# A change to a kernel

A Trainium2 kernel in Tile for eight cores. Each change is traced through the code before it is run; then its result is given, and at the end why.

## The inputs

From the reference program:

~~~python
D_MODEL = 1024
BATCH = 1
SEQ = 4096
DEPTH = 1
N_META = 16
LRU_WIDTH = 1024
LRU_HEADS = 8
LRU_BLOCK = LRU_WIDTH // LRU_HEADS
CONV_WIDTH = 4
LRU_C = 8.0
RET_HEADS = 8
RET_QK_DIM = 64
RET_V_DIM = 128
RET_QK_WIDTH = RET_HEADS * RET_QK_DIM
RET_WIDTH = RET_HEADS * RET_V_DIM
CHUNK = 128
ROPE_BASE = 10000.0
MIX_WIDTH = LRU_WIDTH + RET_WIDTH
SPLIT_SIZES = (LRU_WIDTH, LRU_WIDTH, RET_QK_WIDTH, RET_QK_WIDTH, RET_WIDTH, RET_WIDTH)
IN_WIDTH = sum(SPLIT_SIZES)
EPS = 1e-6
kernel_name = 'hymba_style_rglru_retention_hybrid'
_first_inputs = setup_float32
_narrow_inputs = setup_float32
~~~

The reference program's inputs, by name, type and shape, before any split over the cores:

~~~text
x: bfloat16 [1, 4096, 1024]
meta_tokens: bfloat16 [16, 1024]
norm_gain: bfloat16 [1, 1024]
w_in: bfloat16 [1, 1024, 5120]
conv_w: bfloat16 [1, 4, 1024]
conv_b: bfloat16 [1, 1024]
w_rg: bfloat16 [1, 8, 128, 128]
b_rg: bfloat16 [1, 1024]
w_ig: bfloat16 [1, 8, 128, 128]
b_ig: bfloat16 [1, 1024]
lru_lambda: bfloat16 [1, 1024]
ret_norm_gain: bfloat16 [1, 1024]
w_out: bfloat16 [1, 2048, 1024]
final_norm_gain: bfloat16 [1024]
~~~

## The kernel

This version passes the check below. Parts that the changes do not touch are left out, as marked.

~~~python
import numpy as np
import ml_dtypes
import concourse.bass as bass
import concourse.tile as tile
from concourse import mybir
from concourse.kernels.custom_comms.operand import get_peer_info
from concourse.libnrt import PhysicalAddress, logical_to_physical_core_id
F32 = mybir.dt.float32
BF = mybir.dt.bfloat16
ACT = mybir.ActivationFunctionType
ALU = mybir.AluOpType
GROUPS = [list(range(8))]
NT = 528
PRE = 16
EPS = 1e-6
SET_EXP = "exp_and_others"
SET_LN = "natural_log_exp_and_others"
SET_SQRT = "sqrt_and_others"
SET_SILU = "silu_and_others"
C_LX, C_LG, C_Q, C_K, C_V, C_RG = 0, 1024, 2048, 2560, 3072, 4096
def input_shard_spec():
    return {}
def _tables():
# ... lines 24 to 69 left out
    return cb, cs, cf, wd.astype(ml_dtypes.bfloat16)
def _peer0(arm):
    base = arm.logical - arm.logical % 8
    return PhysicalAddress.from_phys(
        logical_to_physical_core_id(base, arm.node_id_4), node_id=arm.node_id_4
    )
def kernel(tc: tile.TileContext, ins: dict, outs: list) -> None:
    nc = tc.nc
    PE, DVE, SC, PL, SP = nc.tensor, nc.vector, nc.scalar, nc.gpsimd, nc.sync
# ... lines 79 to 86 left out
    with ExitStack() as es:
# ... lines 88 to 90 left out
        drp = es.enter_context(tc.tile_pool(name="drp", bufs=1, space=bass.MemoryType.DRAM))
# ... lines 92 to 95 left out
        pid = SP.partition_id()
        cb = cst.tile([128, 4096], BF, name="cb")
        ident = cst.tile([128, 128], BF, name="ident")
        maskb = cb[:].rearrange("p (n j a c) -> p n a j c", n=4, j=4, a=2)
        cs = cst.tile([128, 2, NT], BF, name="cs")
        cf = cst.tile([128, 251], F32, name="cf")
# ... lines 102 to 108 left out
        xs = big.tile([128, 4, 1024], BF, name="xs")
        fg = cst.tile([128, 1024], BF, name="fg")
        wd = big.tile([128, 28, 128], BF, name="wd")
        with tc.sbuf_pool(name="st", bufs=1) as st:
            warm = st.tile([128, 512], BF, name="warm")
            DVE.memset(warm[:], 0.0)
            wps = psB.tile([128, 512], F32, name="wps", tag="B")
            for n in range(13):
                PE.matmul(wps[:], warm[:, 0:128], warm[:], start=True, stop=True)
            vrowN = st.tile([8, 128], BF, name="vrowN")
            vrowA = cst.tile([72, 128], BF, name="vrowA")
            xp = st.tile([128, 128], BF, name="xp")
            mt = st.tile([128, 128], BF, name="mt")
            def vload(eng, dst, nm):
                eng.dma_start(out=dst, in_=ins[nm][0, :].rearrange("(t c) -> t c", c=128))
            def load_x(eng, reg, c):
                eng.dma_start(out=xs[:, c, :], in_=x[0, bass.ds(reg * 512 + c * 128, 128), :])
# ... lines 126 to 140 left out
            for n, nm in ((0, "conv_b"), (3, "lru_lambda"), (1, "b_rg"), (2, "b_ig"), (4, "ret_norm_gain")):
                vload(PL, vrowA[32 + n * 8 : 40 + n * 8, :], nm)
            def put_w(t, col, parts=1):
                n = 512 // parts
                for b in range(parts):
                    SP.dma_start(
                        out=t[:, :, b * n : (b + 1) * n],
                        in_=w_in[0, :, col + b * n : col + (b + 1) * n].rearrange("(k p) c -> p k c", p=128),
                    )
            def load_w(col, name, parts=1, hold=False):
                t = wp.tile([128, 8, 512], BF, name=name, tag="w")
                if not hold:
                    put_w(t, col, parts)
                return t
            w_lx = [load_w(C_LX, "wlx0", 2)]
            w_k = load_w(C_K, "wk")
            wg = big.tile([128, 2, 8, 128], BF, name="wg")
# ... lines 158 to 171 left out
            for e in range(2):
                for hf in range(2):
                    t = wp.tile([128, 8, 512], BF, name=f"wo{e}{hf}", tag="w")
# ... lines 175 to 181 left out
            vec = cst.tile([128, 10, 8], F32, name="vec")
            cw = [vec[:, n, :] for n in range(4)]
            convb, lam, rgain, gain = vec[:, 4, :], vec[:, 7, :], vec[:, 8, :], vec[:, 9, :]
            hb = cst.tile([128, 2, 8], F32, name="hb")
            uT = big.tile([128, 8, NT], BF, name="uT")
            xpre = st.tile([128, 128], BF, name="xpre")
            ss = st.tile([128, 5], F32, name="ss")
            rs = st.tile([128, 5], F32, name="rs")
            def sumsq(c, eng):
                src, w = (xs[:, c], 1024) if c < 4 else (xpre[:], 128)
                junk = st.tile([128, 1024], BF, name=f"junk{eng}")
                if eng == 0:
                    SC.activation(junk[:, 0:w], src, ACT.Square, accum_out=ss[:, c : c + 1])
                else:
                    DVE.scalar_tensor_tensor(
                        junk[:, 0:w], src, 1.0, src, ALU.mult, ALU.mult, accum_out=ss[:, c : c + 1]
                    )
            def rstd(c0, c1, src=None):
                SC.activation(
                    rs[:, c0:c1], ss[:, c0:c1] if src is None else src, ACT.Ln, scale=1.0 / 1024, bias=EPS
                )
                SC.activation(rs[:, c0:c1], rs[:, c0:c1], ACT.Exp, scale=-0.5)
            dg = st.tile([128, 5, 128], BF, name="dg")
            tps = {}
            def warmup(n):
                for _ in range(n):
                    PE.matmul(wps[:], warm[:, 0:128], warm[:], start=True, stop=True)
            def diag(c):
                DVE.tensor_scalar(dg[:, c, :], ident[:], rs[:, c : c + 1], None, ALU.mult)
            def norm_t(c):
                for b in range(2):
                    tp = psB.tile([128, 4, 128], F32, name="tp", tag="B")
                    for k in range(4):
                        f = b * 512 + k * 128
                        PE.matmul(
                            tp[:, k, :], xs[:, c, f : f + 128], dg[:, c, :], start=True, stop=True,
                            skip_group_check=True,
                        )
                    tps[c, b] = tp
            def norm_e(c, b, eng):
# ... lines 222 to 229 left out
                else:
                    for k in range(4):
                        SC.activation(
                            uT[:, b * 4 + k, c0 : c0 + 128], tps[c, b][:, k, :], ACT.Copy,
                            scale=gain[:, b * 4 + k : b * 4 + k + 1],
                        )
            order = tc.manual_schedule(engines={mybir.EngineType.Activation})
            order.__enter__()
            with tc.manual_schedule(engines={mybir.EngineType.DVE}):
# ... lines 239 to 241 left out
                vps = psA.tile([128, 80], BF, name="vps", tag="A")
                PE.transpose(vps[:, 0:8], vrowN[:], ident[:8, :8])
                warmup(2)
                diag(0)
# ... lines 246 to 250 left out
                norm_t(1)
                DVE.tensor_scalar(xpre[:], xp[:], nflg, None, ALU.mult)
                DVE.scalar_tensor_tensor(xpre[:], mt[:], flg, xpre[:], ALU.mult, ALU.add)
                sumsq(4, 1)
                rsp = psA.tile([128, 1], F32, name="rsp", tag="A")
                PE.matmul(rsp[:], rowsum, ss[:, 4:5], start=True, stop=True)
                warmup(3)
                norm_e(0, 0, 1)
                rstd(4, 5, rsp[:])
                diag(4)
                tpp = psA.tile([128, 128], F32, name="tpp", tag="A")
                PE.matmul(tpp[:], xpre[:], dg[:, 4, :], start=True, stop=True)
                warmup(2)
                norm_e(1, 0, 0)
# ... lines 265 to 282 left out
        kT = big.tile([128, 4, NT], BF, name="kT")
        qT = big.tile([128, 4, 512], BF, name="qT")
        vv = [big.tile([128, 1024], BF, name=f"v{c}") for c in range(4)]
        vm = big.tile([16, 1024], BF, name="vm")
        kt = [big.tile([128, 512], BF, name=f"kt{c}") for c in range(4)]
        ktm = big.tile([16, 512], BF, name="ktm")
        Tc = [big.tile([128, 4, 128], BF, name=f"Tc{c}") for c in range(4)]
        Sall = big.tile([128, 8, 512], BF, name="Sall")
        Sloc = big.tile([128, 512], BF, name="Sloc")
        Ub = [big.tile([128, 4, 128], BF, name=f"Ub{c}") for c in range(4)]
        Lall = big.tile([128, 8, 16], F32, name="Lall")
        Lloc = big.tile([128, 8, 2], F32, name="Lloc")
        hin = big.tile([128, 8], F32, name="hin")
        h15 = big.tile([128, 8], F32, name="h15")
        lq = es.enter_context(tc.sbuf_pool(name="lq", bufs=1))
        a_all = lq.tile([128, 8, NT], F32, name="a_all", tag="at")
        a_t = [a_all[:, j, :] for j in range(8)]
        ti = [lq.tile([128, NT], BF, name=f"ti{j}") for j in range(8)]
        xc = [lq.tile([128, NT], BF, name=f"xc{j}") for j in range(8)]
        b2 = [lq.tile([128, NT], BF, name=f"b2{j}") for j in range(8)]
        hy = [t[:, 0:512] for t in xc]
        lg = [t[:, 0:512] for t in b2]
        with tc.sbuf_pool(name="lru", bufs=1) as lp:
            swp = lp.tile([128, 4, NT], BF, name="swp")
            sums = lp.tile([128, 8], F32, name="sums")
            spre = lp.tile([128, 8], F32, name="spre")
            def half2(t):
                return t.rearrange("p (a n) -> p a n", a=2)
            def proj2(w, j, a_outer=False):
                ps = psA.tile([128, 2, 512], F32, name="ps2", tag="A")
                ka = [(k, a) for k in range(8) for a in range(2)]
                if a_outer:
                    ka.sort(key=lambda t: t[1])
                for k, a in ka:
                    if True:
                        PE.matmul(
                            ps[:, a, 0:264],
                            w[:, k, j * 128 : (j + 1) * 128],
# ... lines 321 to 325 left out
            def lru_front(j):
                ps = proj2(w_lx[j // 4], j % 4, j < 2)
                lx = lp.tile([128, 3 + NT], BF, name="lx", tag="lx", bufs=2)
                DVE.memset(lx[:, 0:3], 0.0)
                SC.activation(half2(lx[:, 3 : 3 + NT]), ps, ACT.Copy)
                cv = [lp.tile([128, NT], BF, name=f"cv{n}", bufs=2 if n == 3 else 1) for n in range(4)]
                DVE.tensor_scalar(cv[0][:], lx[:, 0:NT], cw[0][:, j : j + 1], None, ALU.mult)
                DVE.tensor_scalar(
                    cv[3][:], lx[:, 3 : 3 + NT], cw[3][:, j : j + 1], convb[:, j : j + 1], ALU.mult, ALU.add
                )
                for n in (2, 1):
                    DVE.tensor_scalar(cv[n][:], lx[:, n : n + NT], cw[n][:, j : j + 1], None, ALU.mult)
                DVE.tensor_tensor(cv[3][:], cv[3][:], cv[2][:], ALU.add)
                DVE.tensor_tensor(cv[1][:], cv[1][:], cv[0][:], ALU.add)
                DVE.tensor_tensor(xc[j][:], cv[3][:], cv[1][:], ALU.add)
            def lru_gates(j):
                gp = []
                for g in range(2):
                    ps = psA.tile([128, 2, 512], F32, name="ps2", tag="A")
                    for a in range(2):
                        PE.matmul(
                            ps[:, a, 0:264],
                            wg[:, g, j, :],
                            xc[j][:, a * 264 : (a + 1) * 264],
                            start=True,
                            stop=True,
                        )
                    gp.append(ps[:, :, 0:264])
                tr = lp.tile([128, NT], F32, name="tr", tag="tr", bufs=2)
                SC.activation(
                    half2(tr[:]), gp[0], ACT.Tanh, bias=hb[:, 0, j : j + 1], scale=0.5, accum_out=sums[:, j : j + 1]
                )
                SC.activation(half2(ti[j][:]), gp[1], ACT.Tanh, bias=hb[:, 1, j : j + 1], scale=0.5)
                SC.activation(a_t[j], tr[:], ACT.Exp, bias=nc4[:, j : j + 1], scale=nc4[:, j : j + 1])
                a2 = lp.tile([128, NT], F32, name="asq", tag="asq", bufs=2)
                PL.tensor_tensor(a2[:], a_t[j], a_t[j], ALU.mult)
                tl = lp.tile([128, NT], F32, name="tl", tag="tl", bufs=2)
                SC.activation(tl[:], tr[:], ACT.Tanh, bias=c4[:, j : j + 1], scale=c4[:, j : j + 1])
                DVE.tensor_reduce(spre[:, j : j + 1], tr[:, 0:PRE], mybir.AxisListType.X, ALU.add)
                DVE.scalar_tensor_tensor(b2[j][:], a2[:], 1.0, tl[:], ALU.add, ALU.mult)
                DVE.scalar_tensor_tensor(ti[j][:], ti[j][:], 1.0, xc[j][:], ALU.add, ALU.mult)
                PL.tensor_scalar(ti[j][:, 0:PRE], ti[j][:, 0:PRE], flg, None, ALU.mult)
            def rope(t, c0, n, j0):
                t = t[:, j0 : j0 + 2]
                sw = swp[:, j0 : j0 + 2, 0:n]
                for b in range(4):
                    s = b ^ 1
                    PL.dma_start(out=sw[b * 32 : b * 32 + 32], in_=t[s * 32 : s * 32 + 32])
                co = cs[:, 0:1, c0 : c0 + n].to_broadcast([128, 2, n])
                si = cs[:, 1:2, c0 : c0 + n].to_broadcast([128, 2, n])
                DVE.tensor_tensor(t, t, co, ALU.mult)
                DVE.tensor_tensor(sw, sw, si, ALU.mult)
                DVE.tensor_tensor(t, t, sw, ALU.add)
            def k_proj(j):
                ps = proj2(w_k, j)
                SC.activation(half2(kT[:, j, :]), ps, ACT.Copy)
            def v_proj(c):
                for a in range(2):
                    ps = psB.tile([128, 512], F32, name="psv1", tag="B")
                    for k in range(8):
                        PE.matmul(
                            ps[:],
                            uT[:, k, PRE + c * 128 : PRE + (c + 1) * 128],
                            w_v[a][:, k, :],
                            start=k == 0,
                            stop=k == 7,
                        )
                    SC.activation(vv[c][:, a * 512 : (a + 1) * 512], ps[:], ACT.Copy)
            def v_meta():
                psm = psB.tile([128, 8, 16], F32, name="psm", tag="B")
                for h in range(8):
                    for k in range(8):
                        PE.matmul(
                            psm[:, h, :],
                            w_v[h // 4][:, k, (h % 4) * 128 : (h % 4 + 1) * 128],
# ... lines 401 to 404 left out
                vmT = lp.tile([128, 8, 16], BF, name="vmT")
# ... lines 406 to 408 left out
            def v_meta_t():
                psv = psB.tile([16, 8, 128], BF, name="psv", tag="B")
                for h in range(8):
                    PE.transpose(psv[:, h, :], vmts[0][:, h, :], ident[:])
                SC.activation(vm[:], psv[:].rearrange("p h e -> p (h e)"), ACT.Copy)
            def k_tok(c):
                n = 128 if c < 4 else 16
                c0 = PRE + c * 128 if c < 4 else 0
                pk = psB.tile([128, 4, 128], BF, name="pk", tag="B")
                for j in range(4):
                    PE.transpose(pk[:n, j, :], kT[:, j, c0 : c0 + n], ident[:])
                dst = kt[c] if c < 4 else ktm
                dec = kdec[:, c, :] if c < 4 else mdec
                DVE.tensor_tensor(
                    dst[:].rearrange("p (h d) -> p h d", h=8),
                    pk[:n].rearrange("p j (a d) -> p (j a) d", a=2),
                    dec.unsqueeze(2).to_broadcast([n, 8, 64]),
                    ALU.mult,
                )
            def kv_step(c):
                if c == 0:
                    kvps.append(psB.tile([128, 4, 128], F32, name="pkv", tag="B"))
                ps = kvps[0]
                kt_, v_ = (ktm, vm) if c == 0 else (kt[c - 1], vv[c - 1])
                for j in range(4):
                    for hh in range(2):
                        h = 2 * j + hh
                        PE.matmul(
                            ps[hh * 64 : hh * 64 + 64, j, :],
                            kt_[:, h * 64 : h * 64 + 64],
                            v_[:, h * 128 : (h + 1) * 128],
                            start=c == 0 and j == 0,
                            stop=c == 4,
                            skip_group_check=True,
                        )
                if c < 4:
# ... lines 445 to 448 left out
            def q_proj(j):
                ps = psB.tile([128, 512], F32, name="psq", tag="B")
                for k in range(8):
                    PE.matmul(ps[:], w_q[:, k, j * 128 : (j + 1) * 128], uT[:, k, PRE:NT], start=k == 0, stop=k == 7)
                SC.activation(qT[:, j, :], ps[:], ACT.Copy)
            def u_state():
                ps = psB.tile([128, 4, 128], F32, name="pU", tag="B")
                for j in range(4):
                    for r in range(7):
                        PE.matmul(
                            ps[:, j, :],
                            wd[:, j * 7 + r, :],
                            Sall[:, r, j * 128 : (j + 1) * 128],
                            start=j == 0 and r == 0,
                            stop=r == 6,
                            skip_group_check=True,
                        )
                for c in range(4):
                    DVE.tensor_tensor(Ub[c][:], ps[:], Tc[c][:], ALU.add)
            vps2 = psB.tile([128, 72], BF, name="vps2", tag="B")
            PE.transpose(vps2[:], vrowA[:], ident[:72, :72])
            DVE.tensor_copy(vec[:, 0:9, :].rearrange("p a t -> p (a t)"), vps2[:])
            DVE.tensor_scalar(hb[:], vec[:, 5:7, :], 0.5, None, ALU.mult)
            lru_front(0)
            lru_front(1)
            c4 = cst.tile([128, 8], F32, name="c4")
            nc4 = cst.tile([128, 8], F32, name="nc4")
            sp1 = lp.tile([128, 4, 8], F32, name="sp1")
            al, e1, ln1, w1 = [sp1[:, n, :] for n in range(4)]
            DVE.tensor_scalar(al, lam, -1.0, None, ALU.mult)
            DVE.tensor_tensor(al, al, lam, ALU.max)
            SC.activation(e1, al, ACT.Exp, scale=-1.0)
            SC.activation(ln1, e1, ACT.Ln, bias=1.0)
            DVE.tensor_scalar(w1, e1, 1.0, -1.0, ALU.add, ALU.add)
            DVE.tensor_scalar(w1, w1, 1e-30, None, ALU.add)
            DVE.tensor_scalar(ln1, ln1, 1e-30, None, ALU.add)
            DVE.reciprocal(w1, w1)
            DVE.tensor_tensor(ln1, ln1, w1, ALU.mult)
            DVE.tensor_tensor(ln1, ln1, e1, ALU.mult)
            DVE.tensor_scalar(al, lam, -1.0, 0.0, ALU.mult, ALU.max)
            DVE.tensor_tensor(ln1, ln1, al, ALU.add)
            DVE.tensor_scalar(c4[:], ln1, 4.0, None, ALU.mult)
            DVE.tensor_scalar(nc4[:], ln1, -4.0, None, ALU.mult)
            SC.preload_act_table_set(SET_EXP)
            k_proj(0)
# ... lines 494 to 526 left out
            kv_step(4)
            with tc.collective(replica_groups=GROUPS, shared_outs=[Sall[:]], sems=1) as cc:
                inc = cc.remote_dma_broadcast_einops(Sall[:], Sloc[:], remote_sem=cc.sems[0], repeat="R p f -> S p R f")
                cc.wait_inc(cc.sems[0], inc, acquire=[Sall[:]])
            q_proj(0)
            lru_gates(7)
            q_proj(1)
            DVE.tensor_tensor(sums[:], sums[:], spre[:], ALU.subtract)
            DVE.scalar_tensor_tensor(sums[:], sums[:], 512.0, nc4[:], ALU.add, ALU.mult)
            SC.activation(Lloc[:, :, 0], sums[:], ACT.Exp)
            SC.preload_act_table_set(SET_SQRT)
            for j in range(8):
                SC.activation(b2[j][:], b2[j][:], ACT.Sqrt, scale=0.25)
                DVE.tensor_tensor(ti[j][:], b2[j][:], ti[j][:], ALU.mult)
                hs = lp.tile([128, NT], F32, name="hs", tag="tl", bufs=2)
                DVE.tensor_tensor_scan(hs[:], a_t[j], ti[j][:], 0.0, ALU.mult, ALU.add)
                PL.tensor_copy(Lloc[:, j, 1:2], hs[:, NT - 1 : NT])
                PL.tensor_copy(h15[:, j : j + 1], hs[:, PRE - 1 : PRE])
                if j == 0:
                    rope(qT[:], PRE, 512, 0)
# ... lines 547 to 550 left out
            rope(qT[:], PRE, 512, 2)
            with tc.collective(replica_groups=GROUPS, shared_outs=[Lall[:]], sems=1) as cc:
                inc = cc.remote_dma_broadcast_einops(
                    Lall[:], Lloc[:].rearrange("p t a -> p (t a)"), remote_sem=cc.sems[0], repeat="R p f -> S p R f"
                )
                cc.wait_inc(cc.sems[0], inc, acquire=[Lall[:]])
        SC.preload_act_table_set(SET_SILU)
        def gate(t, w2, j):
            ps = psB.tile([128, 512], F32, name="psg", tag="B")
            for k in range(8):
                PE.matmul(
                    ps[:],
                    w2[j // 4][:, k, (j % 4) * 128 : (j % 4 + 1) * 128],
                    uT[:, k, PRE:NT],
                    start=k == 0,
                    stop=k == 7,
                )
            SC.activation(t[j], ps[:], ACT.Silu)
            if t is not lg:
                PL.tensor_scalar(t[j], t[j], rgain[:, j : j + 1], None, ALU.mult)
        ps2.close()
        psC = ps1.enter_context(tc.psum_pool(name="psC", bufs=4))
        gath = [drp.tile([8, 128, 1024], BF, name=f"gath{c}") for c in range(2)]
        land = lq.tile([128, 8448], BF, name="land", tag="at")
        land3 = land[:, 0:8192].rearrange("p (r f) -> p r f", r=8)
        land2 = [wp.tile([128, 8, 512], BF, name=f"land2{a}", tag="w") for a in range(2)]
        with tc.sbuf_pool(name="op", bufs=2) as op:
            on_, yr, pss = {}, {}, {}
            rgt = op.tile([128, 8, 512], BF, name="rgt", bufs=1)
            rg = [rgt[:, j, :] for j in range(8)]
            def lru_tail():
                d0 = op.tile([128, 8, 7], F32, name="d0", bufs=1)
                d1 = op.tile([128, 8, 7], F32, name="d1", bufs=1)
                Lv = Lall[:, 0:7, :].rearrange("p r (t a) -> p t r a", a=2)
                def bc(v):
                    return v.unsqueeze(1).to_broadcast([128, 8, 7])
                DVE.tensor_tensor(d0[:], Lv[:, :, :, 0], bc(mA), ALU.mult)
                DVE.tensor_tensor(d0[:], d0[:], bc(nA), ALU.add)
                DVE.tensor_tensor(d1[:], Lv[:, :, :, 1], bc(mH), ALU.mult)
                d2 = op.tile([128, 8, 7], F32, name="d2", bufs=1)
                DVE.tensor_tensor_scan(
                    d2[:].rearrange("p t r -> p (t r)"),
                    d0[:].rearrange("p t r -> p (t r)"),
                    d1[:].rearrange("p t r -> p (t r)"),
                    0.0,
                    ALU.mult,
                    ALU.add,
                )
                DVE.tensor_tensor(hin[:], d2[:, :, 6], h15[:], ALU.add)
                for j in range(8):
                    DVE.tensor_tensor_scan(
                        hy[j], a_t[j][:, PRE:NT], ti[j][:, PRE:NT], hin[:, j : j + 1], ALU.mult, ALU.add
                    )
                    (DVE if j % 2 else PL).tensor_tensor(hy[j], hy[j], lg[j], ALU.mult)
            def att_s(c):
                pS = [psC.tile([128, 4, 128], F32, name="pS", tag="C") for _ in range(2)]
                for h in range(8):
                    j, hh = h // 2, h % 2
                    PE.matmul(
                        pS[hh][:, j, :],
                        kT[hh * 64 : hh * 64 + 64, j, PRE + c * 128 : PRE + (c + 1) * 128],
                        qT[hh * 64 : hh * 64 + 64, j, c * 128 : (c + 1) * 128],
                        start=True,
                        stop=True,
                    )
                sm = op.tile([128, 2, 4, 128], BF, name="sm")
# ... lines 617 to 621 left out
            def att_o(c, sm):
                pO = [psC.tile([128, 4, 128], F32, name="pO", tag="C") for _ in range(2)]
                for h in range(8):
                    j, hh = h // 2, h % 2
                    PE.matmul(
                        pO[hh][:, j, :],
                        sm[:, hh, j, :],
                        vv[c][:, h * 128 : (h + 1) * 128],
                        start=j == 0,
                        stop=False,
                        skip_group_check=True,
                    )
                for h in range(8):
                    j, hh = h // 2, h % 2
                    PE.matmul(
                        pO[hh][:, j, :],
                        qT[hh * 64 : hh * 64 + 64, j, c * 128 : (c + 1) * 128],
                        Ub[c][hh * 64 : hh * 64 + 64, j, :],
                        start=False,
                        stop=True,
                        skip_group_check=True,
                    )
                bs = op.tile([128, 8, 6], F32, name="bs")
                mv = op.tile([128, 8, 2], F32, name="mv")
                rsd = op.tile([128, 2, 8], F32, name="rsd")
                for h in range(8):
                    DVE.bn_stats(bs[:, h, :], pO[h % 2][:, h // 2, :])
                for h in range(8):
                    DVE.bn_aggr(mv[:, h, :], bs[:, h, :])
                DVE.tensor_tensor(rsd[:, 0, :], mv[:, :, 1], epsk[:, c, :], ALU.add)
                SC.activation(rsd[:, 0, :], rsd[:, 0, :], ACT.Ln)
                SC.activation(rsd[:, 0, :], rsd[:, 0, :], ACT.Exp, scale=-0.5)
                DVE.scalar_tensor_tensor(rsd[:, 1, :], mv[:, :, 0], -1.0, rsd[:, 0, :], ALU.mult, ALU.mult)
                on = [op.tile([128, 4, 128], BF, name=f"on{hh}") for hh in range(2)]
                for h in range(8):
                    if h % 2:
                        SC.activation(
                            on[h % 2][:, h // 2, :],
                            pO[h % 2][:, h // 2, :],
                            ACT.Identity,
                            scale=rsd[:, 0, h : h + 1],
                            bias=rsd[:, 1, h : h + 1],
                        )
                    else:
                        DVE.tensor_scalar(
# ... lines 667 to 670 left out
                            ALU.mult,
                            ALU.add,
                        )
                on_[c] = on
            def att_t(c):
                pT = psB.tile([128, 8, 128], BF, name="pT", tag="B")
                for h in range(8):
                    PE.transpose(pT[:, h, :], on_[c][h % 2][:, h // 2, :], ident[:])
                y = op.tile([128, 8, 128], BF, name="yr")
                DVE.tensor_tensor(y[:], pT[:], rgt[:, :, c * 128 : (c + 1) * 128], ALU.mult)
                yr[c] = y
            def out_l(c, a):
                pss.setdefault(c, [])
                for n0, n in [(0, 512)] if c < 3 or a == 0 else [(0, 256), (256, 256)]:
                    ps = psB.tile([128, n], F32, name="psO", tag="B")
                    for e in range(8):
                        PE.matmul(
                            ps[:],
                            hy[e][:, c * 128 : (c + 1) * 128],
                            w_o[a][:, e, n0 : n0 + n],
                            start=e == 0,
                            stop=False,
                            skip_group_check=True,
                        )
                    pss[c].append(ps)
            def out_r(c):
                hr = op.tile([128, 2, 512], F32, name="hr")
                hg = op.tile([128, 512], F32, name="hg", bufs=1)
                oo = op.tile([128, 512], BF, name="oo", bufs=1)
                sq = op.tile([128, 6], F32, name="sq")
                if c < 2:
                    ofull = op.tile([128, 1024], BF, name="of")
                    of = [ofull[:, 0:512], ofull[:, 512:1024]]
                elif c == 2:
                    of = [land2[a][:, 0, :] for a in range(2)]
                else:
                    ofull = land3[:, 0, :]
                    of = [ofull[:, 0:512], ofull[:, 512:1024]]
                fg2 = fg[:].rearrange("p (a n) -> p a n", a=2)
                parts = [(0, 0, 512), (1, 0, 512)] if c < 3 else [(0, 0, 512), (1, 0, 256), (1, 256, 256)]
                for i, (a, n0, n) in enumerate(parts):
                    sl = slice(n0, n0 + n)
                    for e in range(8):
                        PE.matmul(
                            pss[c][i][:], yr[c][:, e, :], w_o[2 + a][:, e, sl], start=False, stop=e == 7,
                            skip_group_check=True,
                        )
                    DVE.tensor_tensor(
                        hr[:, a, sl], pss[c][i][:], xs[:, c, a * 512 + n0 : a * 512 + n0 + n], ALU.add
                    )
                    SC.activation(oo[:, sl], hr[:, a, sl], ACT.Square, accum_out=sq[:, i : i + 1])
                    if i == 0:
                        (PL if c < 3 else DVE).tensor_tensor(hg[:], hr[:, 0], fg2[:, 0], ALU.mult)
                    else:
                        DVE.tensor_tensor(sq[:, 3 + i : 4 + i], sq[:, i : i + 1], sq[:, 0:1] if i == 1 else sq[:, 4:5], ALU.add)
                tot = sq[:, 2 + len(parts) : 3 + len(parts)]
                SC.activation(sq[:, 3:4], tot, ACT.Ln, scale=1.0 / 1024, bias=EPS)
                SC.activation(sq[:, 3:4], sq[:, 3:4], ACT.Exp, scale=-0.5)
                DVE.scalar_tensor_tensor(of[1], hr[:, 1], sq[:, 3:4], fg2[:, 1], ALU.mult, ALU.mult)
                SC.activation(of[0], hg[:], ACT.Copy, scale=sq[:, 3:4])
                send(c, of, ofull if c != 2 else None)
            def send(c, of, full):
                rows = out[0].rearrange("(r n p) f -> r n p f", r=8, n=4)[:, c]
                engs = {r: 8 if r < 4 else 4 for r in range(1, 8)}
                every = tuple(range(1, 8))
                if c < 2:
                    pieces = [(every, c, (lambda r: gath[c][r]), full[:], gath[c], lambda a, b: (rows[a:b], gath[c][a:b]))]
                elif c == 2:
                    pieces = [
                        (
                            every,
                            2 + a,
                            (lambda r, a=a: land2[a][:, r, :]),
                            of[a],
                            land2[a],
                            lambda s, e, a=a: (
                                rows[s:e, :, a * 512 : (a + 1) * 512].rearrange("r p f -> p r f"),
                                land2[a][:, s:e, :],
                            ),
                        )
                        for a in range(2)
                    ]
                else:
                    pieces = [
                        (
                            g,
                            4 + i,
                            (lambda r: land3[:, r, :]),
                            full,
                            land3[:, (0 if i == 0 else 4) : (4 if i == 0 else 8), :],
                            lambda s, e: (rows[s:e].rearrange("r p f -> p r f"), land3[:, s:e, :]),
                        )
                        for i, g in enumerate(((1, 2, 3), (4, 5, 6, 7)))
                    ]
                for arm in tc.SwitchCoreId([mybir.EngineType.Pool, mybir.EngineType.SP], n=256):
                    rank = arm.logical % 8
                    if rank:
                        peer = get_peer_info(arm.pa, _peer0(arm))
                        for group, sem, dst, src, _, _ in pieces:
                            if rank in group:
                                cc[0].remote_dma(
                                    dst(rank),
                                    src,
                                    remote_sem=cc[0].sems[sem],
                                    pid=peer.peer_pid,
                                    routing_id=peer.peer_routing_id,
                                    dma_engine_mask=_engines(rank, peer.peer_dma_mask),
                                )
                    else:
                        cc[0].wait_entry_barrier(synchronizes=[t if c == 3 else t[:] for _, _, _, _, t, _ in pieces])
                        if c < 2:
                            SP.dma_start(out=rows[0], in_=full[:])
                        for i, (group, sem, _, _, t, mv) in enumerate(pieces):
                            cc[0].wait_inc(cc[0].sems[sem], sum(engs[r] for r in group), acquire=[t if c == 3 else t[:]])
                            dst, src = mv(0 if c > 1 and group[0] == 1 else group[0], group[-1] + 1)
                            SP.dma_start(out=dst, in_=src)
            cc = [None]
            def exchange(outs_):
                ctx = tc.collective(replica_groups=GROUPS, shared_outs=outs_, sems=6)
                cc[0] = ctx.__enter__()
                return ctx
            sm = {}
            for j in range(8):
                gate(lg, w_lg, j)
            u_state()
            lru_tail()
            for j in range(4):
                gate(rg, w_rg, j)
            sm[0] = att_s(0)
            gate(rg, w_rg, 4)
            gate(rg, w_rg, 5)
            gate(rg, w_rg, 6)
            gate(rg, w_rg, 7)
            SC.preload_act_table_set(SET_LN)
            att_o(0, sm[0])
            sm[1] = att_s(1)
            out_l(0, 0)
            out_l(0, 1)
            att_t(0)
            att_o(1, sm[1])
            sm[2] = att_s(2)
            ctx = exchange([g[:] for g in gath] + [land2[0][:], land2[1][:], land[:]])
            out_r(0)
            for c in (1, 2):
                out_l(c, 0)
                att_t(c)
                att_o(c + 1, sm[c + 1])
                if c == 1:
                    sm[3] = att_s(3)
                out_l(c, 1)
                out_r(c)
            out_l(3, 0)
            att_t(3)
            out_l(3, 1)
            out_r(3)
            ctx.__exit__(None, None, None)
            order.__exit__(None, None, None)
def _engines(rank, mask):
    bits = [b for b in range(16) if mask >> b & 1]
    if rank < 4:
        want = bits[:8] if rank % 2 == 0 else bits[-8:]
    else:
        want = bits[:4] if rank % 2 == 0 else bits[-4:]
    return sum(1 << b for b in want)
~~~

## The check

Each version is built for the chip and then run in the instruction-level simulator with its race detector on. The run must end, and the outputs must be finite and agree with the reference within bounds. A version can fail by a data race, a semaphore race, a deadlock, NaN or inf, wrong values, a read of memory that it has not written, or a refusal by the build. The simulator fills memory that was never written with NaN and refuses most reads of bytes that still belong to an earlier tile. Tile gives a tile its slot at its first write; tiles of one tag take their slots in the order in which the code first writes them, while other ready work may be reordered; a deadlock over slots is found when the kernel is built.

## Change 1, to the kernel above

~~~diff
--- before.py
+++ after.py
@@ -572,7 +572,8 @@
         psC = ps1.enter_context(tc.psum_pool(name="psC", bufs=4))
         gath = [drp.tile([8, 128, 1024], BF, name=f"gath{c}") for c in range(2)]
         land = lq.tile([128, 8448], BF, name="land", tag="at")
-        land3 = land[:, 0:8192].rearrange("p (r f) -> p r f", r=8)
+        land3 = land[:, 0:8208].rearrange("p (r f) -> p r f", r=8)
+        rstd3 = lq.tile([128, 8], F32, name="rstd3")
         land2 = [wp.tile([128, 8, 512], BF, name=f"land2{a}", tag="w") for a in range(2)]
         with tc.sbuf_pool(name="op", bufs=2) as op:
             on_, yr, pss = {}, {}, {}
@@ -693,6 +694,14 @@
                             skip_group_check=True,
                         )
                     pss[c].append(ps)
+            fg2 = fg[:].rearrange("p (a n) -> p a n", a=2)
+            def out_mm(c, i, a, n0, n):
+                sl = slice(n0, n0 + n)
+                for e in range(8):
+                    PE.matmul(
+                        pss[c][i][:], yr[c][:, e, :], w_o[2 + a][:, e, sl], start=False, stop=e == 7,
+                        skip_group_check=True,
+                    )
             def out_r(c):
                 hr = op.tile([128, 2, 512], F32, name="hr")
                 hg = op.tile([128, 512], F32, name="hg", bufs=1)
@@ -703,39 +712,95 @@
                     of = [ofull[:, 0:512], ofull[:, 512:1024]]
                 elif c == 2:
                     of = [land2[a][:, 0, :] for a in range(2)]
-                else:
-                    ofull = land3[:, 0, :]
-                    of = [ofull[:, 0:512], ofull[:, 512:1024]]
-                fg2 = fg[:].rearrange("p (a n) -> p a n", a=2)
-                parts = [(0, 0, 512), (1, 0, 512)] if c < 3 else [(0, 0, 512), (1, 0, 256), (1, 256, 256)]
-                for i, (a, n0, n) in enumerate(parts):
-                    sl = slice(n0, n0 + n)
-                    for e in range(8):
-                        PE.matmul(
-                            pss[c][i][:], yr[c][:, e, :], w_o[2 + a][:, e, sl], start=False, stop=e == 7,
-                            skip_group_check=True,
-                        )
-                    DVE.tensor_tensor(
-                        hr[:, a, sl], pss[c][i][:], xs[:, c, a * 512 + n0 : a * 512 + n0 + n], ALU.add
-                    )
-                    SC.activation(oo[:, sl], hr[:, a, sl], ACT.Square, accum_out=sq[:, i : i + 1])
-                    if i == 0:
-                        (PL if c < 3 else DVE).tensor_tensor(hg[:], hr[:, 0], fg2[:, 0], ALU.mult)
-                    else:
-                        DVE.tensor_tensor(sq[:, 3 + i : 4 + i], sq[:, i : i + 1], sq[:, 0:1] if i == 1 else sq[:, 4:5], ALU.add)
-                tot = sq[:, 2 + len(parts) : 3 + len(parts)]
-                SC.activation(sq[:, 3:4], tot, ACT.Ln, scale=1.0 / 1024, bias=EPS)
+                for a in range(2):
+                    out_mm(c, a, a, 0, 512)
+                    DVE.tensor_tensor(hr[:, a], pss[c][a][:], xs[:, c, a * 512 : (a + 1) * 512], ALU.add)
+                    SC.activation(oo[:], hr[:, a], ACT.Square, accum_out=sq[:, a : a + 1])
+                    if a == 0:
+                        PL.tensor_tensor(hg[:], hr[:, 0], fg2[:, 0], ALU.mult)
+                        DVE.tensor_scalar(sq[:, 2:3], sq[:, 0:1], 1.0 / 1024, EPS, ALU.mult, ALU.add)
+                SC.activation(sq[:, 3:4], sq[:, 1:2], ACT.Ln, scale=1.0 / 1024, bias=sq[:, 2:3])
                 SC.activation(sq[:, 3:4], sq[:, 3:4], ACT.Exp, scale=-0.5)
                 DVE.scalar_tensor_tensor(of[1], hr[:, 1], sq[:, 3:4], fg2[:, 1], ALU.mult, ALU.mult)
                 SC.activation(of[0], hg[:], ACT.Copy, scale=sq[:, 3:4])
                 send(c, of, ofull if c != 2 else None)
+            def out_last():
+                c = 3
+                hr = op.tile([128, 2, 512], F32, name="hr")
+                oo = op.tile([128, 512], BF, name="oo", bufs=1)
+                sq = op.tile([128, 6], F32, name="sq")
+                mine = land3[:, 0, :]
+                for i, (a, n0, n) in enumerate([(0, 0, 512), (1, 0, 256), (1, 256, 256)]):
+                    out_mm(c, i, a, n0, n)
+                    f0 = a * 512 + n0
+                    h = hr[:, a, n0 : n0 + n]
+                    DVE.tensor_tensor(h, pss[c][i][:], xs[:, c, f0 : f0 + n], ALU.add)
+                    SC.activation(oo[:, n0 : n0 + n], h, ACT.Square, accum_out=sq[:, i : i + 1])
+                    if i < 2:
+                        DVE.tensor_tensor(mine[:, f0 : f0 + n], h, fg[:, f0 : f0 + n], ALU.mult)
+                    if i == 0:
+                        DVE.tensor_scalar(sq[:, 3:4], sq[:, 0:1], 1.0 / 1024, EPS, ALU.mult, ALU.add)
+                        send_a()
+                    if i == 1:
+                        DVE.scalar_tensor_tensor(
+                            sq[:, 4:5], sq[:, 1:2], 1.0 / 1024, sq[:, 3:4], ALU.mult, ALU.add
+                        )
+                DVE.tensor_tensor(mine[:, 768:1024], hr[:, 1, 256:512], fg[:, 768:1024], ALU.mult)
+                SC.activation(sq[:, 5:6], sq[:, 2:3], ACT.Ln, scale=1.0 / 1024, bias=sq[:, 4:5])
+                SC.activation(mine[:, 1024:1025], sq[:, 5:6], ACT.Exp, scale=-0.5)
+                SC.activation(sq[:, 5:6], sq[:, 5:6], ACT.Exp, scale=-0.5)
+                DVE.tensor_tensor(mine[:, 1025:1026], sq[:, 5:6], mine[:, 1024:1025], ALU.subtract)
+                send_b()
+            def to0(arm, dst, src, sem):
+                rank = arm.logical % 8
+                peer = get_peer_info(arm.pa, _peer0(arm))
+                cc[0].remote_dma(
+                    dst,
+                    src,
+                    remote_sem=cc[0].sems[sem],
+                    pid=peer.peer_pid,
+                    routing_id=peer.peer_routing_id,
+                    dma_engine_mask=_engines(rank, peer.peer_dma_mask),
+                )
+            def send_a():
+                for arm in tc.SwitchCoreId([mybir.EngineType.Pool, mybir.EngineType.SP], n=256):
+                    rank = arm.logical % 8
+                    if rank:
+                        to0(arm, land3[:, rank, 0:512], land3[:, 0, 0:512], 4)
+                    else:
+                        cc[0].wait_entry_barrier(synchronizes=[land3[:, 1:8, 0:512]])
+                        cc[0].wait_inc(cc[0].sems[4], 40, acquire=[land3[:, 1:8, 0:512]])
+            def send_b():
+                rows = out[0].rearrange("(r n p) f -> r n p f", r=8, n=4)[:, 3]
+                E = mybir.EngineType
+                for arm in tc.SwitchCoreId([E.Pool, E.SP, E.DVE], n=256):
+                    rank = arm.logical % 8
+                    if rank:
+                        to0(arm, land3[:, rank, 512:1026], land3[:, 0, 512:1026], 5 if rank < 4 else 6)
+                    else:
+                        cc[0].wait_entry_barrier(synchronizes=[land3[:, 1:8, 512:1026]])
+                        for g, sem, inc in (((0,), 0, 0), ((1,), 5, 24), ((2, 3), 0, 0), ((4, 5), 6, 16), ((6, 7), 0, 0)):
+                            if inc:
+                                hi = 4 if sem == 5 else 8
+                                cc[0].wait_inc(cc[0].sems[sem], inc, acquire=[land3[:, g[0] : hi, 512:1026]])
+                            e = g[-1] + 1
+                            DVE.tensor_tensor(
+                                rstd3[:, g[0] : e], land3[:, g[0] : e, 1024], land3[:, g[0] : e, 1025], ALU.add
+                            )
+                            for r in g:
+                                DVE.tensor_scalar(
+                                    land3[:, r, 0:1024], land3[:, r, 0:1024], rstd3[:, r : r + 1], None, ALU.mult
+                                )
+                            SP.dma_start(
+                                out=rows[g[0] : e].rearrange("r p f -> p r f"), in_=land3[:, g[0] : e, 0:1024]
+                            )
             def send(c, of, full):
                 rows = out[0].rearrange("(r n p) f -> r n p f", r=8, n=4)[:, c]
                 engs = {r: 8 if r < 4 else 4 for r in range(1, 8)}
                 every = tuple(range(1, 8))
                 if c < 2:
                     pieces = [(every, c, (lambda r: gath[c][r]), full[:], gath[c], lambda a, b: (rows[a:b], gath[c][a:b]))]
-                elif c == 2:
+                else:
                     pieces = [
                         (
                             every,
@@ -749,18 +814,6 @@
                             ),
                         )
                         for a in range(2)
-                    ]
-                else:
-                    pieces = [
-                        (
-                            g,
-                            4 + i,
-                            (lambda r: land3[:, r, :]),
-                            full,
-                            land3[:, (0 if i == 0 else 4) : (4 if i == 0 else 8), :],
-                            lambda s, e: (rows[s:e].rearrange("r p f -> p r f"), land3[:, s:e, :]),
-                        )
-                        for i, g in enumerate(((1, 2, 3), (4, 5, 6, 7)))
                     ]
                 for arm in tc.SwitchCoreId([mybir.EngineType.Pool, mybir.EngineType.SP], n=256):
                     rank = arm.logical % 8
@@ -777,16 +830,16 @@
                                     dma_engine_mask=_engines(rank, peer.peer_dma_mask),
                                 )
                     else:
-                        cc[0].wait_entry_barrier(synchronizes=[t if c == 3 else t[:] for _, _, _, _, t, _ in pieces])
+                        cc[0].wait_entry_barrier(synchronizes=[t[:] for _, _, _, _, t, _ in pieces])
                         if c < 2:
                             SP.dma_start(out=rows[0], in_=full[:])
                         for i, (group, sem, _, _, t, mv) in enumerate(pieces):
-                            cc[0].wait_inc(cc[0].sems[sem], sum(engs[r] for r in group), acquire=[t if c == 3 else t[:]])
+                            cc[0].wait_inc(cc[0].sems[sem], sum(engs[r] for r in group), acquire=[t[:]])
                             dst, src = mv(0 if c > 1 and group[0] == 1 else group[0], group[-1] + 1)
                             SP.dma_start(out=dst, in_=src)
             cc = [None]
             def exchange(outs_):
-                ctx = tc.collective(replica_groups=GROUPS, shared_outs=outs_, sems=6)
+                ctx = tc.collective(replica_groups=GROUPS, shared_outs=outs_, sems=7)
                 cc[0] = ctx.__enter__()
                 return ctx
             sm = {}
@@ -822,7 +875,7 @@
             out_l(3, 0)
             att_t(3)
             out_l(3, 1)
-            out_r(3)
+            out_last()
             ctx.__exit__(None, None, None)
             order.__exit__(None, None, None)
 def _engines(rank, mask):
~~~

### Trace

1. Hunks in order.
 - `land3` becomes `land[:, 0:8208]` split in 8 rows (tag "at"). New `rstd3`, `[128, 8]` F32, in `lq`.
 - `fg2` is hoisted; new `out_mm(c, i, a, n0, n)` holds the eight closing matmuls on `pss[c][i]`.
 - `out_r` loses its c = 3 branch. The Ln now takes `bias=sq[:, 2:3]`, written by DVE.
 - New `out_last` writes products without the rstd factor into `land3[:, 0, :]`, plus rstd as two bf16 columns, 1024 and 1025.
 - New `to0`, `send_a` (sem 4) and `send_b` (sems 5 and 6, DVE inside the switch).
 - `send` loses its c = 3 pieces; `sems=6` becomes `sems=7`; the last call becomes `out_last()`.

2. Row size and slot. 8208 / 8 = 1026 elements, or 2052 bytes per row; row 7 ends at element 8208, below 8448. `land` occupies 8448 × 2 = 16896 bytes and `a_all` 8 × 528 × 4 = 16896 bytes, so the "at" slot does not grow. `rstd3` adds 32 bytes of data. Row starts are even byte addresses, which is what a bf16 operand needs.

3. Is the slot free when peers write? The last reads of `a_t` are the scans in `lru_tail`, before `exchange([... land[:]])`. The whole `land[:]` is still handed over there, and the enter call has not moved relative to `lru_tail`. The first local write is now `mine[:, 0:512]` in `out_last`, later than that call, as the old write was.

4. PSUM inputs of `out_last`. For c = 3 and a = 1, `out_l` appends tiles for (0, 256) and (256, 256), after the 512-wide tile for a = 0. The list `[(0, 0, 512), (1, 0, 256), (1, 256, 256)]` meets `pss[3][0..2]` with equal widths. Each accumulation was opened with `start=e == 0` and closes at `stop=e == 7`. For c < 3, `out_mm(c, a, a, 0, 512)` meets `pss[c][0..1]`, both 512 wide. No tile is added to tag "B" and the matmul order is as before.

5. The mean in `out_r`. sq2 = sq0/1024 + EPS, then Ln(sq1/1024 + sq2). That equals Ln((sq0 + sq1)/1024 + EPS). The bias is a `[128, 1]` F32 SBUF operand, which ACTIVATE takes. `sq[:, 2:3]` is written in the a == 0 trip, before the Ln.

6. The mean in `out_last`. At i = 0, sq3 = sq0/1024 + EPS. At i = 1, sq4 = sq1/1024 + sq3. After i = 2, Ln(sq2/1024 + sq4) goes to sq5. The sum covers 512 + 256 + 256 columns with one EPS. The first Exp writes column 1024 in bf16; the second turns sq5 into rstd in place, after the first has read it. ScalarE is a strict FIFO, and Tile tracks these accesses. Column 1025 is sq5 minus column 1024, the rounding remainder. Their F32 sum restores rstd to about 16 bits. The sums of squares stay in F32.

7. Are all 1026 columns of row 0 written before they are read? Columns 0:512 at i = 0, 512:768 at i = 1, 768:1024 after the loop, then 1024 and 1025. `send_a` reads 0:512 after its write; `send_b` reads 512:1026 after all of them. Elements 8208:8448 are never read. `oo` gets 0:512, 0:256 and 256:512 from ScalarE alone, and `hr` uses columns 0:512, 512:768 and 768:1024.

8. Semaphore counts. `_engines` gives 8 engines to ranks 1 to 3 and 4 engines to ranks 4 to 7. Sem 4 receives 3 × 8 + 4 × 4 = 40, and the wait is 40. Sem 5 receives 24 from ranks 1 to 3; the wait is 24. Sem 6 receives 16 from ranks 4 to 7; the wait is 16. The indices are 0, 1 (c < 2), 2, 3 (c = 2) and 4, 5, 6, so 7 suffice. Could sem 4 fill early from a core's second transfer? That transfer increments 5 or 6, so no foreign increment reaches 4. The Trainium skill's page on DMA warns that only the full count means that all data has landed; each wait here is for the full sum of its semaphore.

9. The loop in `send_b` on rank 0, by hand.
 - g = (0,): e = 1, no wait; reads columns 1024 and 1025 of row 0, writes `rstd3[:, 0:1]`, scales row 0 in place, stores `rows[0:1]`.
 - g = (1,): waits 24, acquires `land3[:, 1:4, 512:1026]`; scales row 1, stores it.
 - g = (2, 3): `inc` is 0, but rows 2 and 3 were acquired in the trip before.
 - g = (4, 5): waits 16, acquires rows 4:8.
 - g = (6, 7): covered by that acquire; e = 8, the last store is `rows[6:8]`.
 Every row from 0 to 7 is scaled and stored once.

10. Who orders columns 0:512 of rows 1 to 7 with the DVE scaling? `send_b` acquires only 512:1026. The first half comes from `wait_inc(cc[0].sems[4], 40, acquire=[land3[:, 1:8, 0:512]])` in `send_a`, earlier in the code, on the same tile. The acquire names these bytes, so Tile's access history gives DVE a dependency on it. Together the two acquires cover 0:1026 of rows 1 to 7. Row 0 is not acquired any more, unlike the old `land3[:, 0:4, :]`; it is only written locally, since peers' destinations are `land3[:, rank, ...]` with rank from 1 to 7.

11. In-place scaling against other users of the row. On rank 0 no remote DMA reads row 0, because the sending calls are under `if rank:`. On other ranks the DVE part does not run. `send_a` on those ranks reads 0:512 while DVE writes 512:768, which is disjoint. Each store follows the scaling of the same slice, a dependency Tile sees. Input and output of `tensor_scalar` coincide exactly, so the overlap hazard of the two-port mode, which concerns shifted operands, does not arise.

12. Can the early `send_a` hang? On rank 0 it occupies Pool and SP until sem 4 reaches 40. The rest of `out_last` uses PE, DVE and ScalarE, and needs nothing that Pool or SP issues later. Peers' sends depend on their own `mine[:, 0:512]` and the entry barrier. The `wait_inc` calls belong to the collective; `send_b` lists DVE as an engine, and no DVE instruction that another engine needs follows it. The dependencies run forward only, so no cycle is found.

13. Operand rules. `rstd3[:, r : r + 1]` is an F32 `[128, 1]` scalar and legal. `land3[:, g[0] : e, 1024]` has shape `[128, n]`, as has `rstd3[:, g[0] : e]`. All DVE inputs start at partition 0. Pool touches no PSUM: the hg product reads `hr` in SBUF. `rstd3` is first written inside an arm; its tile and tag are of its own, so it shares no slot with an earlier tile of `lq`.

14. Numbers. Rank data is rounded to bf16 before scaling and again after it, where it was rounded once after scaling (first half: once). That adds roughly one bf16 rounding, small beside the existing bf16 operands. The omitted lines of `att_o`, `att_s` and the others are not altered by the diff.

15. Weighing. No fault was found in counts, coverage, slots or arithmetic. The riskiest new access is the DVE in-place scaling of rows 1 to 7 inside the switch, where one half comes from `send_a` and the other from `send_b`; the two `acquire=` lists close it. Remaining doubt lies in the partial acquires of a shared tile and a DVE arm in the switch. The forecast is a pass.

Verdict before the run: it passes the check (chance of passing: 77 in 100).

### Result

The version passed the check.

## Why change 1 passed

A near version produced NaN or inf:

~~~text
concourse.bass_interp.WorkerFailure: Worker process crashed during simulation: 3 (exit code 1)
Worker 3 raised bass_rust.NonfiniteError: land_1220 has 2 nan elements, 0.0030398832684824903%
~~~

From that version to this one:

~~~diff
--- before.py
+++ after.py
@@ -574,5 +574,5 @@
         land = lq.tile([128, 8448], BF, name="land", tag="at")
         land3 = land[:, 0:8208].rearrange("p (r f) -> p r f", r=8)
-        rstd3 = [land3[:, r, 1024:1026].bitcast(F32) for r in range(8)]
+        rstd3 = lq.tile([128, 8], F32, name="rstd3")
         land2 = [wp.tile([128, 8, 512], BF, name=f"land2{a}", tag="w") for a in range(2)]
         with tc.sbuf_pool(name="op", bufs=2) as op:
@@ -748,5 +748,7 @@
                 DVE.tensor_tensor(mine[:, 768:1024], hr[:, 1, 256:512], fg[:, 768:1024], ALU.mult)
                 SC.activation(sq[:, 5:6], sq[:, 2:3], ACT.Ln, scale=1.0 / 1024, bias=sq[:, 4:5])
-                SC.activation(rstd3[0], sq[:, 5:6], ACT.Exp, scale=-0.5)
+                SC.activation(mine[:, 1024:1025], sq[:, 5:6], ACT.Exp, scale=-0.5)
+                SC.activation(sq[:, 5:6], sq[:, 5:6], ACT.Exp, scale=-0.5)
+                DVE.tensor_tensor(mine[:, 1025:1026], sq[:, 5:6], mine[:, 1024:1025], ALU.subtract)
                 send_b()
             def to0(arm, dst, src, sem):
@@ -782,7 +784,12 @@
                                 hi = 4 if sem == 5 else 8
                                 cc[0].wait_inc(cc[0].sems[sem], inc, acquire=[land3[:, g[0] : hi, 512:1026]])
+                            e = g[-1] + 1
+                            DVE.tensor_tensor(
+                                rstd3[:, g[0] : e], land3[:, g[0] : e, 1024], land3[:, g[0] : e, 1025], ALU.add
+                            )
                             for r in g:
-                                DVE.tensor_scalar(land3[:, r, 0:1024], land3[:, r, 0:1024], rstd3[r], None, ALU.mult)
-                            e = g[-1] + 1
+                                DVE.tensor_scalar(
+                                    land3[:, r, 0:1024], land3[:, r, 0:1024], rstd3[:, r : r + 1], None, ALU.mult
+                                )
                             SP.dma_start(
                                 out=rows[g[0] : e].rearrange("r p f -> p r f"), in_=land3[:, g[0] : e, 0:1024]
~~~

The riskiest place is how rstd travels to core 0. It shares a row with bf16 products, and `send_b` reads both through the bf16 view `land3[:, 0, 512:1026]`, so whatever lies in columns 1024 and 1025 is judged as bf16 by that send.

The near version wrote a float32 there through `land3[:, r, 1024:1026].bitcast(F32)`. Its low 16 bits are arbitrary mantissa bits. Read as a bf16 element, they are NaN whenever the eight exponent bits happen to be all ones and the fraction is not zero. The message says this: `land_1220 has 2 nan elements`. The percentage fits 2 of 65792 elements, so likely one remote row's transfer, 128 partitions by 514 columns (512:1026), where two partitions drew such bits. The value of rstd itself need not be wrong.

This version keeps every stored element a real bf16 number: `mine[:, 1024:1025]` gets the rounded Exp, `mine[:, 1025:1026]` the finite remainder from `ALU.subtract`. Core 0 adds them into the F32 tile `rstd3`.

The halves of rows 1 to 7 are ordered by the two `acquire=` lists. `wait_inc` holds no engine; later accesses to the acquired bytes wait, and `land3[:, 1:8, 0:512]` together with the `512:1026` acquires covers all that DVE reads of those rows; row 0 is written by core 0 itself.

The trace in hindsight. The forecast was right. Steps 6 and 7 decided it: two bf16 columns, both written before `send_b`, with rstd restored by an F32 sum. They describe the protection without saying what a float32 packed there would have done.

Step 12 is false in "it occupies Pool and SP until sem 4 reaches 40": `wait_inc` executes nothing by default and holds no engine; later accesses to the acquired bytes wait. Its conclusion of no cycle stands.

The other counts hold on recount: 8 × 1026 = 8208, below 8448; 3 × 8 + 4 × 4 = 40; 24 and 16; seven semaphores.

Step 15's doubts, the partial acquires and the DVE arm, are settled for the simulator by the pass. A chip run is not run.

To carry over. When a float32 is packed into a bf16 tile by a bitcast and sent with it, check whether the checker tests those bytes as bf16: the low half can look like NaN, while a rounded value plus its remainder stays finite.
